# A change to a kernel

A Trainium2 kernel in raw Bass for eight cores. Each change is traced through the code before it is run; then its result is given, and at the end why.

## The inputs

From the reference program:

~~~python
D_MODEL = 1024
BATCH = 8
SEQ = 2048
DEPTH = 2
PLE_DIM = 256
EPS = 1e-6
MIX_W = D_MODEL
GLA_W = MIX_W // 2
DIL_W = MIX_W - GLA_W
GLA_HEADS = 4
GLA_DV = GLA_W // GLA_HEADS
GLA_DK = GLA_DV // 2
GLA_QK = GLA_HEADS * GLA_DK
GLA_LOWRANK = 16
GLA_TAU = 16.0
GLA_CHUNK = 16
DIL_HD = 64
DIL_HEADS = DIL_W // DIL_HD
DIL_PATTERNS = ((128, 1), (512, 4), (2048, 16))
BAND = 128
BLK = 128
REL_BUCKETS = 32
REL_MAX_DIST = 2048
D_FF = 4 * D_MODEL
NEG = -1e30
IN_SIZES = (GLA_QK, GLA_QK, GLA_W, GLA_W, GLA_LOWRANK, DIL_W, DIL_W, DIL_W)
IN_W = sum(IN_SIZES)
IN_SPLITS = tuple(int(c) for c in np.cumsum(IN_SIZES)[:-1])
def setup_inputs(seed: int = 0) -> dict:
    key = jax.random.key(seed)
    ks = jax.random.split(key, 20)
    nrm = lambda k, shape, s: jax.random.normal(k, shape, jnp.float32) * s
    gain = lambda k, shape: 1.0 + 0.05 * jax.random.normal(k, shape, jnp.float32)
    return {
        "x": nrm(ks[0], (BATCH, SEQ, D_MODEL), 1.0),
        "p": nrm(ks[1], (DEPTH, BATCH, SEQ, PLE_DIM), 1.0),
        "w_in": nrm(ks[2], (DEPTH, D_MODEL, IN_W), D_MODEL ** -0.5),
        "w_gla_a2": nrm(ks[3], (DEPTH, GLA_LOWRANK, GLA_QK), GLA_LOWRANK ** -0.5),
        "b_gla_a": nrm(ks[4], (DEPTH, GLA_QK), 0.1),
        "gla_norm_g": gain(ks[5], (DEPTH, GLA_DV)),
        "w_out": nrm(ks[6], (DEPTH, MIX_W, D_MODEL), MIX_W ** -0.5),
        "rel_bias": nrm(ks[7], (REL_BUCKETS, DIL_HEADS), 0.1),
        "pre_mix_g": gain(ks[8], (DEPTH, D_MODEL)),
        "post_mix_g": gain(ks[9], (DEPTH, D_MODEL)),
        "pre_mlp_g": gain(ks[10], (DEPTH, D_MODEL)),
        "post_mlp_g": gain(ks[11], (DEPTH, D_MODEL)),
        "w_mlp_in": nrm(ks[12], (DEPTH, D_MODEL, D_FF), D_MODEL ** -0.5),
        "w_mlp_out": nrm(ks[13], (DEPTH, D_FF, D_MODEL), D_FF ** -0.5),
        "w_ple_gate": nrm(ks[14], (DEPTH, D_MODEL, D_MODEL), D_MODEL ** -0.5),
        "w_ple_proj": nrm(ks[15], (DEPTH, PLE_DIM, D_MODEL), PLE_DIM ** -0.5),
    }
~~~

## The kernel

This version passes the check below. Parts that the changes do not touch are left out, as marked.

~~~python
import numpy as np
import concourse.bass as bass
import concourse.mybir as mybir
from concourse.bass_utils import run_bass_kernel_spmd
F32 = mybir.dt.float32
BF16 = mybir.dt.bfloat16
ALU = mybir.AluOpType
AF = mybir.ActivationFunctionType
SEQ = 2048
D = 1024
DEPTH = 2
IN_W = 3088
EPS = 1e-6
VROW = 768
LOADS_A = (("gv", 16), ("dq", 16), ("out", 16)) + tuple(("mlp%d" % i, 16) for i in range(16)) + (("gate", 16),)
LOADS_B = (("dk", 16), ("out", 16)) + tuple(("mlp%d" % i, 16) for i in range(16)) + (("gate", 16),)
def _load_value(loads, layer, name):
    total = sum(n for _, n in loads)
    upto = 0
    for nm, n in loads:
        upto += n
        if nm == name:
            return layer * total + upto
    raise KeyError(name)
def val_a(layer, name):
    return _load_value(LOADS_A, layer, name)
def val_b(layer, name):
    return _load_value(LOADS_B, layer, name)
NVD = 6
RES16 = [4 * (rho % 4) + rho // 4 for rho in range(16)]
def _att_doubles():
    stages = [(hh, m, 4) for hh in range(2) for m in range(4)]
    for hh in range(2):
        for c in range(4):
            if c > 0:
                kinds = [0, 1, 3, 2]
            elif hh == 0:
                kinds = [0, 1, 3]
            else:
                kinds = [1, 0, 3]
            stages += [(hh, c, kind) for kind in kinds]
    return [(stages[2 * j], stages[2 * j + 1]) for j in range(len(stages) // 2)]
DOUBLES = _att_doubles()
NDB = len(DOUBLES)
N16 = 4
def _unit_first(hh, c, kind):
    return kind != 4 and kind == (0 if (c > 0 or hh == 0) else 1)
def _unit_ends(hh, c, kind):
    return kind == (2 if c > 0 else 3)
UNIT_END = [j for hh in range(2) for c in range(4) for j, d in enumerate(DOUBLES)
            if any(s[0] == hh and s[1] == c and _unit_ends(*s) for s in d)]
PROJ_AT = [1, 3, 5, 7, 9, 11, 13, 15]
def _t5_bucket_np(dist):
    dist = np.asarray(dist, np.int64)
    d = np.maximum(dist, 1).astype(np.float32)
    large = 16 + (np.log(d / np.float32(16)) / np.float32(np.log(128.0)) * np.float32(16)).astype(np.int32)
    large = np.minimum(large, 31)
    return np.where(dist < 16, dist, large).astype(np.int64)
def _bias_tables():
# ... lines 60 to 63 left out
    i4 = np.array([4 * a + b for b in range(4) for a in range(32)])
    for (dil, prev, order) in [(1, True, i1), (1, False, i1), (4, True, i4), (4, False, i4), (16, False, np.arange(128))]:
        if prev:
            j = q + 128 - k
# ... lines 68 to 74 left out
def build(n_layers=DEPTH):
    nc = bass.Bass("TRN2", target_bir_lowering=False)
    def din(name, shape):
        return nc.dram_tensor(name, shape, F32, kind="ExternalInput").ap()
# ... lines 79 to 93 left out
    bias_d = din("bias_tab", [128, 5 * 8 * 128])
    ident_d = din("ident", [128, 128])
    caus_d = din("caus", [128, 128])
    out_d = nc.dram_tensor("out", [SEQ, D], F32, kind="ExternalOutput").ap()
    hs_d = nc.dram_tensor("h_between", [SEQ, D], F32).ap()
    vs_d = nc.dram_tensor("v_natural", [SEQ, VROW], BF16).ap()
    sb = nc.alloc_sbuf_tensor
    h = sb("h", [128, 16, D], F32)
    h_base = nc.sbuf_base - 16 * D * 4
    ident = sb("ident_sb", [128, 128], BF16)
    caus = sb("caus_sb", [128, 128], F32)
    onesf = sb("onesf", [128, 128], F32)
    gcols = sb("gcols", [128, DEPTH, 2, 8], F32)
    negb = sb("negb", [128, DEPTH, 2], F32)
    gng = sb("gng", [128, DEPTH], F32)
    ss = sb("ss", [128, 16], F32)
    sq = sb("sq", [128, 16], F32)
    rstd = sb("rstd", [128, 16], F32)
    epsc = sb("epsc", [128, 2], F32)
    junk = sb("junk", [128, D], BF16)
    xs = [sb("xs%d" % j, [128, D], BF16) for j in range(2)]
    tmp4 = sb("tmp4", [128, D], F32)
    tmp4_base = nc.sbuf_base - D * 4
    gbc = sb("gbc", [128, 1, D], F32)
    wbV = nc.alloc_sbuf_tensor_at("wbV", [128, 8, 512], BF16, offset=tmp4_base)
    Vn = nc.alloc_sbuf_tensor_at("Vn", [128, 2, 3, 16, 192], BF16, offset=h_base)
    biasM = nc.alloc_sbuf_tensor_at("biasM", [128, 5, 8, 128], BF16, offset=h_base + 36864)
    e16 = nc.alloc_sbuf_tensor_at("e16", [128, 2, SEQ], BF16, offset=h_base + 36864 + 10240)
    wbA = sb("wbA", [128, 8, 512], BF16)
    wbB = sb("wbB", [128, 8, 512], BF16)
    wbs = (wbA, wbB)
    ARENA = 112 * 1024
    arena = sb("arena", [128, ARENA], mybir.dt.uint8)
    base = nc.sbuf_base - ARENA
    base = base - base % 32
    cur = [base]
    def at(name, shape, dt):
        size = (4 if dt == F32 else 2)
        for n in shape[1:]:
            size *= n
        t = nc.alloc_sbuf_tensor_at(name, shape, dt, offset=cur[0])
        cur[0] += (size + 31) // 32 * 32
        assert cur[0] <= base + ARENA, (name, cur[0] - base)
        return t
    xnT = at("xnT", [128, 8, SEQ], BF16)
    mixT = at("mixT", [128, 8, SEQ], BF16)
    inner = cur[0]
    glrT = at("glrT", [128, SEQ], BF16)
    wa2 = at("wa2", [128, 256], BF16)
    qgz = at("qgz", [128, 2, SEQ], BF16)
# ... lines 144 to 172 left out
    PP = [nc.alloc_psum_tensor("pp%d" % i, [128, 1024], F32) for i in range(4)]
    def bank(i):
        return PP[i // 2][:, (i % 2) * 512:(i % 2) * 512 + 512]
    def bank_bf(i):
        return bank(i).bitcast(BF16).rearrange("p (a b) -> p a b", b=128)
    def S(name):
        return nc.alloc_semaphore(name)
    d_ident, d_caus, d_small, d_wa2, d_gbc, d_out = S("d_ident"), S("d_caus"), S("d_small"), S("d_wa2"), S("d_gbc"), S("d_out")
    d_x = [S("d_x%d" % g) for g in range(4)]
    d_wA, d_wB, d_wB0, d_wB1 = S("d_wA"), S("d_wB"), S("d_wB0"), S("d_wB1")
    d_wV, d_bias, d_vst, d_hs, d_pbf, d_wpp = S("d_wV"), S("d_bias"), S("d_vst"), S("d_hs"), S("d_pbf"), S("d_wpp")
    d_v = [S("d_v0"), S("d_v1")]
    d_h = [S("d_h%d" % t) for t in range(16)]
    p_tr, p_glr, p_gx, p_gq, p_gk, p_gv, p_kgT = S("p_tr"), S("p_glr"), S("p_gx"), S("p_gq"), S("p_gk"), S("p_gv"), S("p_kgT")
    p_att, p_kv, p_o, p_ssq, p_gg = S("p_att"), S("p_kv"), S("p_o"), S("p_ssq"), S("p_gg")
    p_v, p_dqk, p_qk, p_pv, p_unit, p_out = S("p_v"), S("p_dqk"), S("p_qk"), S("p_pv"), S("p_unit"), S("p_out")
    p_m1, p_m2, p_ptr, p_gate, p_proj = S("p_m1"), S("p_m2"), S("p_ptr"), S("p_gate"), S("p_proj")
    a_nss, a_nsq, a_xs, a_glr, a_e1, a_ln = S("a_nss"), S("a_nsq"), S("a_xs"), S("a_glr"), S("a_e1"), S("a_ln")
    a_Eq, a_t1, a_cc, a_alast, a_kg, a_gv, a_Sb = S("a_Eq"), S("a_t1"), S("a_cc"), S("a_alast"), S("a_kg"), S("a_gv"), S("a_Sb")
    a_osb, a_osq, a_oln, a_oex, a_silu = S("a_osb"), S("a_osq"), S("a_oln"), S("a_oex"), S("a_silu")
    a_exp, a_rln, a_rex = S("a_exp"), S("a_rln"), S("a_rex")
    a_ess, a_esq, a_hsq, a_fb, a_pT, a_hT, a_sg = S("a_ess"), S("a_esq"), S("a_hsq"), S("a_fb"), S("a_pT"), S("a_hT"), S("a_sg")
    v_init, v_nrc, v_xT, v_zero, v_scan, v_sub, v_qg = S("v_init"), S("v_nrc"), S("v_xT"), S("v_zero"), S("v_scan"), S("v_sub"), S("v_qg")
    v_kd, v_kgT, v_S0, v_Sf, v_att, v_orn, v_gmix = S("v_kd"), S("v_kgT"), S("v_S0"), S("v_Sf"), S("v_att"), S("v_orn"), S("v_gmix")
    v_one, v_vst, v_dq, v_dk, v_amix = S("v_one"), S("v_vst"), S("v_dq"), S("v_dk"), S("v_amix")
    v_erc, v_est, v_h, v_hid, v_hc, v_sgm, v_ple = S("v_erc"), S("v_est"), S("v_h"), S("v_hid"), S("v_hc"), S("v_sgm"), S("v_ple")
    def n_tr(l, u):
        return l * 48 + u + 1
    def query1(par, hh, nb):
        v = qT[64 * hh:64 * hh + 64, par, (nb // 4) * 512:(nb // 4) * 512 + 512].rearrange("p (r a) -> p r a", a=32)
        return v[:, :, 8 * (nb % 4):8 * (nb % 4) + 8]
    def query4(par, hh, c, r):
        return qT[64 * hh:64 * hh + 64, par, c * 512 + r * 128:c * 512 + (r + 1) * 128]
    def query16(par, hh, rho):
        v = qT[64 * hh:64 * hh + 64, par, :].rearrange("p (c q) -> p c q", c=4)
        return v[:, :, 32 * rho:32 * rho + 32]
    def mm_acc(ps, lhs_list, rhs_list):
        n = len(lhs_list)
        for i in range(n):
            ins = nc.tensor.matmul(ps, lhsT=lhs_list[i], rhs=rhs_list[i], start=(i == 0), stop=(i == n - 1))
        return ins
    def pe():
        nc.tensor.wait_ge(d_ident, 16)
        nc.tensor.wait_ge(v_init, 3)
        def front(l):
            def values(t):
                if t == 0:
                    nc.tensor.wait_ge(d_wV, 16 * (l + 1))
                    if l > 0:
                        nc.tensor.wait_ge(a_sg, l * 32)
                nc.tensor.wait_ge(v_xT, l * 32 + t + 1)
                if l * 16 + t >= 4:
                    nc.tensor.wait_ge(v_vst, l * 16 + t - 3)
                mm_acc(bank(t % 4), [xnT[:, dc, t * 128:(t + 1) * 128] for dc in range(8)],
                       [wbV[:, dc, :] for dc in range(8)]).then_inc(p_v, 1)
# ... lines 228 to 232 left out
        def transposes(l, u0, nt):
            for i in range(nt):
# ... lines 235 to 249 left out
                for dc in range(8):
                    ins = nc.tensor.transpose(out=pt[:, dc, :], in_=xs[j][:, dc * 128:(dc + 1) * 128], identity=ident[:, :])
                ins.then_inc(p_tr, 1)
        def gla(l):
            nc.tensor.wait_ge(v_zero, 2 * l + 2)
# ... lines 255 to 264 left out
            for pr in range(2):
                g = l * 2 + pr
                tile_gv = [0]
                def gv_tile():
                    t = tile_gv[0]
                    tile_gv[0] += 1
                    k = g * 16 + t
                    if t > 0:
                        nc.tensor.wait_ge(a_gv, k)
                    elif pr == 1:
                        nc.tensor.wait_ge(v_Sf, g * 16)
                    mm_acc(bank(7)[:, 0:256], [xnT[:, dc, t * 128:(t + 1) * 128] for dc in range(8)],
                           [wbA[:, dc, pr * 256:(pr + 1) * 256] for dc in range(8)]).then_inc(p_gv, 1)
                nc.tensor.wait_ge(d_wB0, 32 * (g + 1))
                for half in range(2):
                    tgs = (2 * half, 2 * half + 1)
                    for tg in tgs:
                        s_ = tg % 2
# ... lines 283 to 288 left out
                        nc.tensor.matmul(bank(s_), lhsT=wa2[:, pr * 128:(pr + 1) * 128], rhs=glrT[:, tg * 512:(tg + 1) * 512],
                                         start=True, stop=True).then_inc(p_gx, 1)
                    gv_tile()
                    for tg in tgs:
# ... lines 293 to 311 left out
                    for tg in tgs:
# ... lines 313 to 320 left out
                        for ch in range(4):
                            ins = nc.tensor.transpose(out=pt[:, ch, :], in_=kgT[:, s_, ch * 128:(ch + 1) * 128],
                                                      identity=ident[:, :])
                        ins.then_inc(p_kgT, 1)
                    for _ in range(2):
                        gv_tile()
                def chunk_a(n):
                    a2 = n % 2
                    csl = slice(n * 128, (n + 1) * 128)
                    nc.tensor.wait_ge(v_kd, g * 4 + n // 4 + 1)
                    nc.tensor.wait_ge(v_qg, 2 * (g * 4 + n // 4 + 1))
# ... lines 332 to 335 left out
                    for hh in range(2):
                        ins = nc.tensor.matmul(bank(2 + a2)[:, hh * 128:(hh + 1) * 128], lhsT=kdT[:, csl], rhs=qgz[:, hh, csl],
                                               start=True, stop=True, skip_group_check=True)
                    ins.then_inc(p_att, 1)
                    nc.tensor.wait_ge(a_kg, g * 4 + 4)
                    nc.tensor.wait_ge(a_gv, g * 16 + 16)
                    if n >= 2:
                        nc.tensor.wait_ge(v_Sf, g * 16 + n - 1)
                    nc.tensor.matmul(bank(6 + a2)[:, 0:256], lhsT=kg[:, n, :], rhs=gv[:, n, :], start=True,
                                     stop=True).then_inc(p_kv, 1)
                def chunk_b(n):
                    a2 = n % 2
                    csl = slice(n * 128, (n + 1) * 128)
                    nc.tensor.wait_ge(v_att, g * 16 + n + 1)
                    if n == 0:
# ... lines 351 to 356 left out
                    for hh in range(2):
                        ob = bank(4 + hh)[:, (n % 4) * 128:(n % 4 + 1) * 128]
                        nc.tensor.matmul(ob, lhsT=gv[:, n, hh * 128:(hh + 1) * 128], rhs=attm[:, a2, hh, :],
                                         start=True, stop=False, skip_group_check=True)
                        nc.tensor.matmul(ob, lhsT=Sb[:, n % 3, hh * 128:(hh + 1) * 128], rhs=qgz[:, hh, csl],
                                         start=False, stop=True, skip_group_check=True).then_inc(p_o, 1)
                def epi_ssq(tg):
                    for hh in range(2):
                        k = g * 8 + tg * 2 + hh
                        nc.tensor.wait_ge(a_osq, k + 1)
                        if tg == 0:
                            nc.tensor.wait_ge(a_e1, g * 4 + 4)
                        else:
                            nc.tensor.wait_ge(a_silu, k - 1)
                        nc.tensor.matmul(bank(hh), lhsT=onesf[:, :], rhs=scr[:, hh, 1, :], start=True,
                                         stop=True).then_inc(p_ssq, 1)
                def epi_gg(tg):
                    nc.tensor.wait_ge(d_wB1, 16 * (5 * l + 1 + 2 * (pr + 1)))
                    for hh in range(2):
                        k = g * 8 + tg * 2 + hh
                        nc.tensor.wait_ge(a_oln, k + 1)
                        mm_acc(bank(hh), [wbB[:, dc, (2 + hh) * 128:(3 + hh) * 128] for dc in range(8)],
                               [xnT[:, dc, tg * 512:(tg + 1) * 512] for dc in range(8)]).then_inc(p_gg, 1)
# ... lines 380 to 390 left out
                epi_gg(3)
        def dilated(l):
            nc.tensor.wait_ge(a_silu, (l * 2 + 2) * 8)
            nc.tensor.wait_ge(a_osb, (l * 2 + 2) * 8)
            nc.tensor.wait_ge(v_Sf, (l * 2 + 2) * 16)
            nc.tensor.wait_ge(d_wA, val_a(l, "dq"))
            nc.tensor.wait_ge(d_wB, val_b(l, "dk"))
            def project(pr, j):
                n = (l * 4 + pr) * 8 + j
                tsl = slice((j // 2) * 512, (j // 2 + 1) * 512)
                if n >= 2 and j % 2 == 0:
                    nc.tensor.wait_ge(v_dq, n // 2)
                elif n >= 2:
                    nc.tensor.wait_ge(v_dk, 3 * (n // 2))
                mm_acc(bank(6 + j % 2), [wbs[j % 2][:, dc, pr * 128:(pr + 1) * 128] for dc in range(8)],
                       [xnT[:, dc, tsl] for dc in range(8)]).then_inc(p_dqk, 1)
            def logits(pr, j):
                b = l * 4 + pr
                par = b % 2
                g = b * NDB + j
                if g >= 2:
                    nc.tensor.wait_ge(a_exp, g - 1)
                if j == 0:
                    nc.tensor.wait_ge(v_dq, (b + 1) * 4)
                    nc.tensor.wait_ge(v_dk, (b + 1) * 12)
                for half in range(2):
                    hh, c, kind = DOUBLES[j][half]
                    lb = bank(2 * (g % 2) + half)
                    lo = 128 if (kind == 0 and c == 0) else 0
                    head = 2 * pr + hh
                    nc.tensor.matmul(lb[:, lo:512], lhsT=ident[:, :],
                                     rhs=biasM[:, kind, head, :].unsqueeze(1).to_broadcast([128, (512 - lo) // 128, 128]),
                                     start=True, stop=False, skip_group_check=True)
                    for i in range(lo // 128, 4):
                        if kind == 4:
                            kt, kb, qs = kT16, RES16[4 * c + i], query16(par, hh, 4 * c + i)
                        elif kind < 2:
                            kt, kb, qs = kT1, 4 * c + i - 1 + kind, query1(par, hh, 4 * c + i)
                        else:
                            kt, kb, qs = kT4, 4 * (c - 3 + kind) + i, query4(par, hh, c, i)
                        ks = kt[64 * hh:64 * hh + 64, par, kb * 128:(kb + 1) * 128]
                        ins = nc.tensor.matmul(lb[:, i * 128:(i + 1) * 128], lhsT=ks, rhs=qs, start=False, stop=(i == 3),
                                               skip_group_check=True)
                ins.then_inc(p_qk, 1)
            def weighted(pr, j):
                b = l * 4 + pr
                n = b * (NDB - N16) + j - N16
                if j == N16:
                    nc.tensor.wait_ge(d_v[pr % 2], NVD * 16 * (l * 2 + pr // 2 + 1))
                nc.tensor.wait_ge(a_exp, b * NDB + j + 1)
                for half in range(2):
                    hh, c, kind = DOUBLES[j][half]
                    k = b * 8 + hh * 4 + c
                    ob = bank(4 + k % 2)
                    first = _unit_first(hh, c, kind)
                    if first and k >= 2:
                        nc.tensor.wait_ge(v_amix, k - 1)
                    for i in range(1 if (kind == 0 and c == 0) else 0, 4):
                        if kind < 2:
                            vt = Vn[:, pr % 2, 0, 4 * c + i - 1 + kind, 64 * hh:64 * hh + 128]
                            oc = ob.rearrange("p (r a) -> p r a", a=32)[:, :, 8 * i:8 * i + 8]
                        else:
                            vt = Vn[:, pr % 2, 1, 4 * (c - 3 + kind) + i, 64 * hh:64 * hh + 128]
                            oc = ob[:, i * 128:(i + 1) * 128]
                        ins = nc.tensor.matmul(oc, lhsT=vt, rhs=ebf[:, n % 3, half * 512 + i * 128:half * 512 + (i + 1) * 128],
                                               start=first, stop=False, skip_group_check=True)
                        first = False
                    if half == 1:
                        ins.then_inc(p_pv, 1)
                    if _unit_ends(hh, c, kind):
                        for rho in range(16):
                            ins = nc.tensor.matmul(ob[:, 32 * rho:32 * rho + 32], lhsT=Vn[:, pr % 2, 2, RES16[rho], 64 * hh:64 * hh + 128],
                                                   rhs=e16[:, hh, rho * 128 + 32 * c:rho * 128 + 32 * c + 32],
                                                   start=False, stop=(rho == 15), skip_group_check=True)
                        ins.then_inc(p_unit, 1)
            for j in range(8):
                project(0, j)
            nc.tensor.wait_ge(d_bias, 16 * (l + 1))
            for pr in range(4):
                for j in range(NDB):
                    logits(pr, j)
                    if j > N16:
                        weighted(pr, j - 1)
                    elif j == 0 and pr > 0:
                        weighted(pr - 1, NDB - 1)
                    if pr < 3 and j in PROJ_AT:
                        project(pr + 1, PROJ_AT.index(j))
            weighted(3, NDB - 1)
        def out_proj(l):
            nc.tensor.wait_ge(d_wA, val_a(l, "out"))
            nc.tensor.wait_ge(d_wB, val_b(l, "out"))
            nc.tensor.wait_ge(v_amix, (l * 4 + 4) * 8)
            nc.tensor.wait_ge(v_gmix, (l * 2 + 2) * 8)
            for t in range(16):
                pp = PP[t % 2]
                if t >= 2:
                    nc.tensor.wait_ge(v_est, l * 32 + t - 1)
                for nb_ in range(2):
                    for kc in range(8):
                        ins = nc.tensor.matmul(pp[:, nb_ * 512:(nb_ + 1) * 512], lhsT=mixT[:, kc, t * 128:(t + 1) * 128],
                                               rhs=wbs[nb_][:, kc, :], start=(kc == 0), stop=(kc == 7))
                ins.then_inc(p_out, 1)
        def mlp(l):
            def up(hf):
# ... lines 495 to 512 left out
            def down(hf):
                nc.tensor.wait_ge(v_hid, (l * 2 + hf + 1) * 64)
                for cb in range(8):
# ... lines 516 to 522 left out
                    for g4 in range(2):
# ... lines 524 to 527 left out
                        for tt in range(4):
                            t = g4 * 4 + tt
                            ins = mm_acc(bank(b)[:, tt * 128:(tt + 1) * 128], [hidT[:, fc, t * 128:(t + 1) * 128] for fc in range(32)],
                                         [wv[:, fc, :] for fc in range(32)])
                        ins.then_inc(p_m2, 1)
            transposes(l, 16, 8)
            up(0)
# ... lines 535 to 538 left out
        def ple(l):
# ... lines 540 to 542 left out
            for t in range(16):
# ... lines 544 to 546 left out
                for kc in range(2):
                    ins = nc.tensor.transpose(out=pt[:, kc, :], in_=pbf[:, t, kc * 128:(kc + 1) * 128], identity=ident[:, :])
                ins.then_inc(p_ptr, 1)
            for hf in range(2):
                transposes(l, 32 + 8 * hf, 8)
# ... lines 552 to 580 left out
    def act():
        act_ = nc.scalar.activation
        nc.scalar.wait_ge(v_init, 3)
        def norm(l, u0, t0, nt, q):
            for i in range(nt):
# ... lines 586 to 593 left out
                if l * 32 + u0 + i > 0:
                    nc.scalar.wait_ge(a_nss, l * 32 + u0 + i)
                    if l > 0 or u0 > 0:
                        nc.scalar.wait_ge(a_ess, l * 32 + (16 if u0 > 0 else 0))
                act_(out=junk[:, :], in_=h[:, t, :], func=AF.Square, accum_out=ss[:, t:t + 1]).then_inc(a_nss, 1)
            nc.scalar.wait_ge(a_nss, l * 32 + u0 + nt)
            act_(out=sq[:, t0:t0 + nt], in_=ss[:, t0:t0 + nt], func=AF.Sqrt, scale=1.0 / D, bias=epsc[:, 0:1]).then_inc(a_nsq, 1)
            nc.scalar.wait_ge(v_nrc, l * 3 + q + 1)
            for i in range(nt):
# ... lines 603 to 609 left out
        def gla(l):
# ... lines 611 to 613 left out
            for pr in range(2):
                g = l * 2 + pr
                tile_gv = [0]
                def gv_copy():
                    t = tile_gv[0]
                    tile_gv[0] += 1
                    nc.scalar.wait_ge(p_gv, g * 16 + t + 1)
                    nc.scalar.copy(out=gv[:, t, :], in_=bank(7)[:, 0:256]).then_inc(a_gv, 1)
# ... lines 622 to 624 left out
                for half in range(2):
# ... lines 626 to 634 left out
                    for tg in tgs:
                        s_ = tg % 2
                        nc.scalar.wait_ge(a_e1, g * 4 + tg + 1)
                        act_(out=scr[:, s_, 0, :], in_=scr[:, s_, 0, :], func=AF.Ln, scale=1.0, bias=epsc[:, 1:2]).then_inc(a_ln, 1)
                    gv_copy()
                    for tg in tgs:
                        s_ = tg % 2
                        nc.scalar.wait_ge(v_scan, 4 * (g * 4 + tg + 1))
                        act_(out=scr[:, s_, 2, :], in_=scr[:, s_, 1, :], func=AF.Exp, scale=-1.0 / 16.0).then_inc(a_Eq, 1)
                    gv_copy()
                    for tg in tgs:
                        s_ = tg % 2
                        nc.scalar.wait_ge(v_sub, g * 4 + tg + 1)
                        act_(out=scr[:, s_, 0, :], in_=scr[:, s_, 0, :], func=AF.Exp, scale=1.0 / 16.0).then_inc(a_t1, 1)
                    gv_copy()
                    for tg in tgs:
                        s_ = tg % 2
                        nc.scalar.wait_ge(a_Eq, g * 4 + tg + 1)
                        act_(out=scr[:, s_, 1, :], in_=scr[:, s_, 1, :], func=AF.Exp, scale=1.0 / 16.0).then_inc(a_cc, 1)
                    gv_copy()
                    for tg in tgs:
# ... lines 656 to 665 left out
                def state(n):
                    nc.scalar.wait_ge(v_Sf, g * 16 + n + 1)
                    if n >= 2:
                        nc.scalar.wait_ge(p_o, g * 32 + 2 * (n - 1))
                    elif n == 1 and pr == 1:
                        nc.scalar.wait_ge(p_o, g * 32)
                    nc.scalar.copy(out=Sb[:, (n + 1) % 3, :], in_=Sf[:, :]).then_inc(a_Sb, 1)
                def epi_copy(tg):
                    for hh in range(2):
                        k = g * 8 + tg * 2 + hh
                        nc.scalar.wait_ge(p_o, g * 32 + 8 * (tg + 1))
                        if tg == 0:
                            nc.scalar.wait_ge(v_kgT, g * 4 + 4)
                        else:
                            nc.scalar.wait_ge(v_gmix, k - 1)
                        nc.scalar.copy(out=scr[:, hh, 0, :], in_=bank(4 + hh)).then_inc(a_osb, 1)
                def epi_square(tg):
                    for hh in range(2):
                        k = g * 8 + tg * 2 + hh
                        nc.scalar.wait_ge(a_osb, k + 1)
                        act_(out=scr[:, hh, 1, :], in_=scr[:, hh, 0, :], func=AF.Square).then_inc(a_osq, 1)
                def epi_ln(tg):
                    for hh in range(2):
                        k = g * 8 + tg * 2 + hh
                        nc.scalar.wait_ge(p_ssq, k + 1)
                        act_(out=scr[:, hh, 1, :], in_=bank(hh), func=AF.Ln, scale=1.0 / 128.0, bias=epsc[:, 0:1]).then_inc(a_oln, 1)
                def epi_exp(tg):
                    for hh in range(2):
                        k = g * 8 + tg * 2 + hh
                        nc.scalar.wait_ge(a_oln, k + 1)
                        act_(out=scr[:, hh, 1, :], in_=scr[:, hh, 1, :], func=AF.Exp, scale=-0.5).then_inc(a_oex, 1)
                def epi_silu(tg):
                    for hh in range(2):
                        k = g * 8 + tg * 2 + hh
                        nc.scalar.wait_ge(p_gg, k + 1)
                        act_(out=scr[:, hh, 2, :], in_=bank(hh), func=AF.Silu).then_inc(a_silu, 1)
                state(0)
                for n in range(16):
# ... lines 704 to 706 left out
                    if tg >= 0 and n % 4 == 0:
                        epi_square(tg)
                    if tg >= 0 and n % 4 == 1:
                        epi_ln(tg)
                        epi_exp(tg)
                    if tg >= 0 and n % 4 == 3:
                        epi_silu(tg)
                    if n % 4 == 3:
                        epi_copy(n // 4)
                epi_square(3)
                epi_ln(3)
                epi_exp(3)
                epi_silu(3)
        def dilated(l):
            nc.scalar.wait_ge(v_gmix, (l * 2 + 2) * 8)
            nc.scalar.wait_ge(p_o, (l * 2 + 2) * 32)
            def exponential(pr, j):
                b = l * 4 + pr
                g = b * NDB + j
                hh, c, kind = DOUBLES[j][0]
                lo = 128 if (kind == 0 and c == 0) else 0
                nc.scalar.wait_ge(p_qk, g + 1)
                if kind == 4:
                    if b > 0:
                        nc.scalar.wait_ge(p_unit, (b - 1) * 8 + 4 * hh + 4)
                    dst = e16[:, hh, c * 512:c * 512 + 1024]
                else:
                    n = b * (NDB - N16) + j - N16
                    if n >= 3:
                        nc.scalar.wait_ge(p_pv, n - 2)
                    dst = ebf[:, n % 3, :]
                act_(out=dst[:, lo:1024], in_=PP[g % 2][:, lo:1024], func=AF.Exp).then_inc(a_exp, 1)
            def inverse(pr, unit):
                k = (l * 4 + pr) * 8 + unit
                hh = unit // 4
                up = slice(64 * hh, 64 * hh + 64)
                sp_ = slice(64 * (1 - hh), 64 * (1 - hh) + 64)
                nc.scalar.wait_ge(p_unit, k + 1)
                if k >= 2:
                    nc.scalar.wait_ge(v_amix, k - 1)
                act_(out=rs[up, k % 2, :], in_=bank(4 + k % 2)[sp_, :], func=AF.Ln).then_inc(a_rln, 1)
                nc.scalar.wait_ge(a_rln, k + 1)
                act_(out=rs[up, k % 2, :], in_=rs[up, k % 2, :], func=AF.Exp, scale=-1.0).then_inc(a_rex, 1)
            for pr in range(4):
                for j in range(NDB):
                    exponential(pr, j)
                    if j - 2 in UNIT_END:
                        inverse(pr, UNIT_END.index(j - 2))
                    if j == 1 and pr > 0:
                        inverse(pr - 1, 7)
            inverse(3, 7)
        def epilogue(src, l, i, t):
            nc.scalar.wait_ge(a_nss, l * 32 + (16 if i < 16 else 32))
            if l * 32 + i > 0:
                nc.scalar.wait_ge(a_ess, l * 32 + i)
            act_(out=junk[:, :], in_=src, func=AF.Square, accum_out=ss[:, t:t + 1]).then_inc(a_ess, 1)
            nc.scalar.wait_ge(a_ess, l * 32 + i + 1)
            act_(out=sq[:, t:t + 1], in_=ss[:, t:t + 1], func=AF.Sqrt, scale=1.0 / D, bias=epsc[:, 0:1]).then_inc(a_esq, 1)
        def out_proj(l):
            nc.scalar.wait_ge(v_nrc, l * 3 + 1)
            for t in range(16):
                nc.scalar.wait_ge(p_out, l * 16 + t + 1)
                epilogue(PP[t % 2][:, :], l, t, t)
        def mlp(l):
            def up(hf):
                for fb in range(8):
                    for q in range(8):
# ... lines 774 to 780 left out
                        if hf == 1 and q == 0 and fb > 0:
                            nc.scalar.wait_ge(v_h, l * 32 + 16 + fb)
                        act_(out=sqr[:, b % 2, :], in_=bank(b), func=AF.Square).then_inc(a_hsq, 1)
                    if hf == 1:
                        epilogue(fbuf[:, fb, :], l, 16 + fb, fb)
            def down(hf):
                for cb in range(8):
                    for g4 in range(2):
                        k = (l * 2 + hf) * 16 + cb * 2 + g4
                        nc.scalar.wait_ge(p_m2, k + 1)
                        if hf == 0 and cb == 0 and g4 == 0:
                            nc.scalar.wait_ge(p_out, l * 16 + 16)
                        if hf == 1 and cb == 0:
                            nc.scalar.wait_ge(v_h, l * 32 + 16 + (4 if g4 == 0 else 8))
                        nc.scalar.copy(out=fbuf[:, g4 * 4:(g4 + 1) * 4, cb * 128:(cb + 1) * 128],
                                       in_=bank(4 + g4).rearrange("p (t c) -> p t c", c=128)).then_inc(a_fb, 1)
# ... lines 797 to 806 left out
        def ple(l):
# ... lines 808 to 811 left out
            for hf in range(2):
# ... lines 813 to 818 left out
                for t8 in range(8):
                    t = 8 * hf + t8
                    for nb_ in range(2):
                        k = (l * 16 + t) * 2 + nb_
                        nc.scalar.wait_ge(p_gate, k + 1)
                        if t > 0:
                            nc.scalar.wait_ge(v_ple, k - 1)
                        act_(out=sgm[:, nb_, :], in_=bank((t % 2) * 2 + nb_), func=AF.Sigmoid).then_inc(a_sg, 1)
        for l in range(n_layers):
            norm(l, 0, 0, 16, 0)
# ... lines 829 to 833 left out
    def dve():
# ... lines 835 to 840 left out
        def values(l, t):
            nc.vector.wait_ge(p_v, l * 16 + t + 1)
            v.tensor_copy(out=Vst[:, t, :].rearrange("p (i o e) -> p i o e", o=3, e=64)[:, :, 0:3:2, :],
                          in_=bank(t % 4).rearrange("p (i o e) -> p i o e", o=2, e=64)).then_inc(v_vst, 1)
        def norm(l, u0, t0, nt, q, gcol):
            nc.vector.wait_ge(a_nsq, l * 3 + q + 1)
            v.reciprocal(out=rstd[:, t0:t0 + nt], in_=sq[:, t0:t0 + nt]).then_inc(v_nrc, 1)
            for i in range(nt):
                u = u0 + i
                c0 = (u if u0 == 0 else i) * 128
                dst = xnT if u0 == 0 else x2T
                if u0 == 0 and i > 0:
                    values(l, i - 1)
                nc.vector.wait_ge(p_tr, n_tr(l, u))
                v.tensor_tensor(out=dst[:, :, c0:c0 + 128], in0=bank_bf(6 + u % 2),
                                in1=gcol.unsqueeze(2).to_broadcast([128, 8, 128]), op=ALU.mult).then_inc(v_xT, 1)
        def gla(l):
            if l > 0:
# ... lines 859 to 861 left out
            for pr in range(2):
# ... lines 863 to 867 left out
                for half in range(2):
                    tgs = (2 * half, 2 * half + 1)
                    for tg in tgs:
# ... lines 871 to 874 left out
                        for ch in range(4):
                            csl = slice(ch * 128, (ch + 1) * 128)
                            v.tensor_tensor_scan(out=scr[:, s_, 1, csl], data0=onesf[:, :], data1=scr[:, s_, 0, csl], initial=0.0,
                                                 op0=ALU.mult, op1=ALU.add).then_inc(v_scan, 1)
                    for tg in tgs:
                        s_ = tg % 2
                        cc3 = scr[:, s_, 1, :].rearrange("p (a b) -> p a b", b=128)
                        nc.vector.wait_ge(v_scan, 4 * (g * 4 + tg + 1))
                        v.tensor_tensor(out=scr[:, s_, 0, :].rearrange("p (a b) -> p a b", b=128), in0=cc3,
                                        in1=cc3[:, :, 127:128].to_broadcast([128, 4, 128]), op=ALU.subtract).then_inc(v_sub, 1)
                    for tg in tgs:
                        s_ = tg % 2
# ... lines 887 to 889 left out
                        for hh in range(2):
                            ps_ = slice(hh * 64, hh * 64 + 64)
                            v.scalar_tensor_tensor(out=qgz[ps_, hh, tsl], in0=bank(2 + s_)[ps_, :], scalar=0.125,
                                                   in1=scr[ps_, s_, 2, :], op0=ALU.mult, op1=ALU.mult).then_inc(v_qg, 1)
                    for tg in tgs:
                        s_ = tg % 2
                        tsl = slice(tg * 512, (tg + 1) * 512)
                        nc.vector.wait_ge(a_cc, g * 4 + tg + 1)
                        nc.vector.wait_ge(p_gk, g * 4 + tg + 1)
                        v.tensor_tensor(out=kdT[:, tsl], in0=bank(4 + s_), in1=scr[:, s_, 1, :], op=ALU.mult).then_inc(v_kd, 1)
                    for tg in tgs:
                        s_ = tg % 2
                        nc.vector.wait_ge(a_t1, g * 4 + tg + 1)
                        if half > 0:
                            nc.vector.wait_ge(p_kgT, g * 4 + tg - 1)
                        v.tensor_tensor(out=kgT[:, s_, :], in0=bank(4 + s_), in1=scr[:, s_, 0, :], op=ALU.mult).then_inc(v_kgT, 1)
                v.memset(Sf[:, :], 0.0).then_inc(v_S0, 1)
                v.memset(Sb[:, 0, :], 0.0).then_inc(v_S0, 1)
                def chunk_a(n):
# ... lines 909 to 912 left out
                    v.tensor_tensor(out=attm[:, a2, :, :], in0=bank(2 + a2)[:, 0:256].rearrange("p (a b) -> p a b", b=128),
                                    in1=caus[:, :].unsqueeze(1).to_broadcast([128, 2, 128]), op=ALU.mult).then_inc(v_att, 1)
                    nc.vector.wait_ge(p_kv, g * 16 + n + 1)
                    nc.vector.wait_ge(a_alast, g * 4 + 4)
# ... lines 917 to 921 left out
                    v.scalar_tensor_tensor(out=Sf[:, :], in0=Sf[:, :], scalar=alast[:, n:n + 1], in1=bank(6 + a2)[:, 0:256],
                                           op0=ALU.mult, op1=ALU.add).then_inc(v_Sf, 1)
                def epi_norm(tg):
                    for hh in range(2):
                        k = g * 8 + tg * 2 + hh
                        nc.vector.wait_ge(a_oex, k + 1)
                        v.tensor_tensor(out=scr[:, hh, 0, :], in0=scr[:, hh, 0, :], in1=scr[:, hh, 1, :],
                                        op=ALU.mult).then_inc(v_orn, 1)
                def epi_mix(tg):
                    tsl = slice(tg * 512, (tg + 1) * 512)
                    nc.vector.wait_ge(d_vst, 64 * (l + 1))
                    for hh in range(2):
                        k = g * 8 + tg * 2 + hh
                        nc.vector.wait_ge(a_silu, k + 1)
                        nc.vector.wait_ge(v_orn, k + 1)
                        v.scalar_tensor_tensor(out=mixT[:, 2 * pr + hh, tsl], in0=scr[:, hh, 0, :], scalar=gng[:, l:l + 1],
                                               in1=scr[:, hh, 2, :], op0=ALU.mult, op1=ALU.mult).then_inc(v_gmix, 1)
# ... lines 939 to 951 left out
        def dilated(l):
            nc.vector.wait_ge(p_o, (l * 2 + 2) * 32)
            nc.vector.wait_ge(v_gmix, (l * 2 + 2) * 8)
            nc.vector.wait_ge(a_Sb, (l * 2 + 2) * 16)
            def project(pr, j):
                b = l * 4 + pr
                n = b * 8 + j
                tsl = slice((j // 2) * 512, (j // 2 + 1) * 512)
                nc.vector.wait_ge(p_dqk, n + 1)
                src = bank(6 + j % 2)
                if j % 2 == 0:
                    v.tensor_scalar(out=qT[:, b % 2, tsl].rearrange("p (r b a) -> p r b a", b=4, r=4),
                                    in0=src.rearrange("p (a b r) -> p r b a", b=4, r=4), scalar1=0.125, scalar2=None,
                                    op0=ALU.mult).then_inc(v_dq, 1)
                else:
                    c = j // 2
                    v.tensor_copy(out=kT16[:, b % 2, :].rearrange("p (s i) -> p s i", s=16)[:, :, 32 * c:32 * c + 32],
                                  in_=src.rearrange("p (a s) -> p s a", s=16)).then_inc(v_dk, 1)
                    v.tensor_copy(out=kT1[:, b % 2, tsl], in_=src).then_inc(v_dk, 1)
                    v.tensor_copy(out=kT4[:, b % 2, tsl].rearrange("p (r i) -> p r i", r=4),
                                  in_=src.rearrange("p (i r) -> p r i", r=4)).then_inc(v_dk, 1)
            def mix(pr, unit):
                k = (l * 4 + pr) * 8 + unit
                hh, c = unit // 4, unit % 4
                up = slice(64 * hh, 64 * hh + 64)
                nc.vector.wait_ge(a_rex, k + 1)
                v.tensor_tensor(out=mixT[up, 4 + pr, c * 512:(c + 1) * 512].rearrange("p (a b r) -> p r b a", b=4, r=4),
                                in0=bank(4 + k % 2)[up, :].rearrange("p (r b a) -> p r b a", b=4, r=4),
                                in1=rs[up, k % 2, :].rearrange("p (r b a) -> p r b a", b=4, r=4), op=ALU.mult).then_inc(v_amix, 1)
            for j in range(8):
                project(0, j)
            for pr in range(4):
                for j in range(NDB):
                    if pr < 3 and j in PROJ_AT:
                        project(pr + 1, PROJ_AT.index(j))
                    if j - 2 in UNIT_END:
                        mix(pr, UNIT_END.index(j - 2))
                    if j == 1 and pr > 0:
                        mix(pr - 1, 7)
            mix(3, 7)
        def epilogue(src, l, i, t):
            k = l * 32 + i
            nc.vector.wait_ge(a_esq, k + 1)
            v.reciprocal(out=rstd[:, t:t + 1], in_=sq[:, t:t + 1]).then_inc(v_erc, 1)
            nc.vector.wait_ge(v_erc, k + 1)
            if k > 0:
                nc.vector.wait_ge(v_h, k)
            if i < 16:
                nc.vector.wait_ge(d_h[t], 16 * (l + 1))
            v.scalar_tensor_tensor(out=tmp4[:, :], in0=src, scalar=rstd[:, t:t + 1], in1=gbc[:, 0, :], op0=ALU.mult,
                                   op1=ALU.mult).then_inc(v_est, 1)
            nc.vector.wait_ge(v_est, k + 1)
            v.tensor_tensor(out=h[:, t, :], in0=h[:, t, :], in1=tmp4[:, :], op=ALU.add).then_inc(v_h, 1)
        def out_proj(l):
            nc.vector.wait_ge(d_gbc, 16 * (2 * l + 1))
            if l > 0:
                nc.vector.wait_ge(v_hid, l * 128)
            for t in range(16):
                epilogue(PP[t % 2][:, :], l, t, t)
        def mlp(l):
            def up(hf):
# ... lines 1013 to 1034 left out
        def ple(l):
            nc.vector.wait_ge(a_xs, (l + 1) * 32)
            for hf in range(2):
# ... lines 1038 to 1043 left out
                for t8 in range(8):
                    t = 8 * hf + t8
                    for nb_ in range(2):
                        k = (l * 16 + t) * 2 + nb_
                        csl = slice(nb_ * 512, (nb_ + 1) * 512)
                        nc.vector.wait_ge(a_sg, k + 1)
                        nc.vector.wait_ge(p_proj, k + 1)
                        v.tensor_tensor(out=sgm[:, nb_, :], in0=bank(4 + t % 2), in1=sgm[:, nb_, :], op=ALU.mult).then_inc(v_sgm, 1)
                        nc.vector.wait_ge(v_sgm, k + 1)
                        v.tensor_tensor(out=h[:, t, csl], in0=h[:, t, csl], in1=sgm[:, nb_, :], op=ALU.add).then_inc(v_ple, 1)
        for l in range(n_layers):
            if l > 0:
# ... lines 1056 to 1065 left out
    def pool():
        dma = nc.gpsimd.dma_start
        def cols(w_ap, c0, n):
            return w_ap[:, c0:c0 + n].rearrange("(kc p) c -> p kc c", p=128)
        def gla_first(l):
            if l > 0:
                nc.gpsimd.wait_ge(p_gate, l * 32)
            dma(out=wbB[:, :, 256:384], in_=cols(w_in_d[l], 1536, 128)).then_inc(d_wB1, 16)
            dma(out=wbB[:, :, 0:128], in_=cols(w_in_d[l], 0, 128)).then_inc(d_wB0, 16)
            dma(out=wbB[:, :, 128:256], in_=cols(w_in_d[l], 256, 128)).then_inc(d_wB0, 16)
            dma(out=wbA[:, :, :], in_=cols(w_in_d[l], 512, 512)).then_inc(d_wA, 16)
        dma(out=ident[:, :], in_=ident_d).then_inc(d_ident, 16)
        dma(out=wbV[:, :, :], in_=cols(w_in_d[0], 2576, 512)).then_inc(d_wV, 16)
        gla_first(0)
        for l in range(n_layers):
# ... lines 1081 to 1084 left out
            if l > 0:
                nc.gpsimd.wait_ge(d_hs, 256 * l)
            dma(out=biasM[:, :, :, :], in_=bias_d.rearrange("p (k h q) -> p k h q", k=5, h=8)).then_inc(d_bias, 16)
            for pr in range(2):
                g = l * 2 + pr
# ... lines 1090 to 1193 left out
_CONST = {}
def _consts():
    if not _CONST:
        kinds = _bias_tables()
        _CONST['idx'] = np.stack([k[0] for k in kinds], 0)
        _CONST['valid'] = np.stack([k[1] for k in kinds], 0)
        _CONST['ident'] = np.eye(128, dtype=np.float32)
        kk = np.arange(128)
        _CONST['caus'] = (kk[:, None] <= kk[None, :]).astype(np.float32)
    return _CONST
# ... lines 1204 to 1228 left out
~~~

## The check

Each version is built for the chip and then run in the instruction-level simulator with its race detector on. The run must end, and the outputs must be finite and agree with the reference within bounds. A version can fail by a data race, a semaphore race, a deadlock, NaN or inf, wrong values, a read of memory that it has not written, or a refusal by the build. The simulator fills memory that was never written with NaN and refuses most reads of bytes that still belong to an earlier tile.

## Change 1, to the kernel above

~~~diff
--- before.py
+++ after.py
@@ -119,6 +119,7 @@
     Vn = nc.alloc_sbuf_tensor_at("Vn", [128, 2, 3, 16, 192], BF16, offset=h_base)
     biasM = nc.alloc_sbuf_tensor_at("biasM", [128, 5, 8, 128], BF16, offset=h_base + 36864)
     e16 = nc.alloc_sbuf_tensor_at("e16", [128, 2, SEQ], BF16, offset=h_base + 36864 + 10240)
+    lgb = nc.alloc_sbuf_tensor_at("lgb", [128, 2, 1024], F32, offset=h_base + 36864 + 10240 + 8192)
     wbA = sb("wbA", [128, 8, 512], BF16)
     wbB = sb("wbB", [128, 8, 512], BF16)
     wbs = (wbA, wbB)
@@ -194,6 +195,7 @@
     a_ess, a_esq, a_hsq, a_fb, a_pT, a_hT, a_sg = S("a_ess"), S("a_esq"), S("a_hsq"), S("a_fb"), S("a_pT"), S("a_hT"), S("a_sg")
     v_init, v_nrc, v_xT, v_zero, v_scan, v_sub, v_qg = S("v_init"), S("v_nrc"), S("v_xT"), S("v_zero"), S("v_scan"), S("v_sub"), S("v_qg")
     v_kd, v_kgT, v_S0, v_Sf, v_att, v_orn, v_gmix = S("v_kd"), S("v_kgT"), S("v_S0"), S("v_Sf"), S("v_att"), S("v_orn"), S("v_gmix")
+    v_lgb = S("v_lgb")
     v_one, v_vst, v_dq, v_dk, v_amix = S("v_one"), S("v_vst"), S("v_dq"), S("v_dk"), S("v_amix")
     v_erc, v_est, v_h, v_hid, v_hc, v_sgm, v_ple = S("v_erc"), S("v_est"), S("v_h"), S("v_hid"), S("v_hc"), S("v_sgm"), S("v_ple")
     def n_tr(l, u):
@@ -409,7 +411,7 @@
                 par = b % 2
                 g = b * NDB + j
                 if g >= 2:
-                    nc.tensor.wait_ge(a_exp, g - 1)
+                    nc.tensor.wait_ge(v_lgb, g - 1)
                 if j == 0:
                     nc.tensor.wait_ge(v_dq, (b + 1) * 4)
                     nc.tensor.wait_ge(v_dk, (b + 1) * 12)
@@ -417,10 +419,6 @@
                     hh, c, kind = DOUBLES[j][half]
                     lb = bank(2 * (g % 2) + half)
                     lo = 128 if (kind == 0 and c == 0) else 0
-                    head = 2 * pr + hh
-                    nc.tensor.matmul(lb[:, lo:512], lhsT=ident[:, :],
-                                     rhs=biasM[:, kind, head, :].unsqueeze(1).to_broadcast([128, (512 - lo) // 128, 128]),
-                                     start=True, stop=False, skip_group_check=True)
                     for i in range(lo // 128, 4):
                         if kind == 4:
                             kt, kb, qs = kT16, RES16[4 * c + i], query16(par, hh, 4 * c + i)
@@ -429,7 +427,7 @@
                         else:
                             kt, kb, qs = kT4, 4 * (c - 3 + kind) + i, query4(par, hh, c, i)
                         ks = kt[64 * hh:64 * hh + 64, par, kb * 128:(kb + 1) * 128]
-                        ins = nc.tensor.matmul(lb[:, i * 128:(i + 1) * 128], lhsT=ks, rhs=qs, start=False, stop=(i == 3),
+                        ins = nc.tensor.matmul(lb[:, i * 128:(i + 1) * 128], lhsT=ks, rhs=qs, start=True, stop=True,
                                                skip_group_check=True)
                 ins.then_inc(p_qk, 1)
             def weighted(pr, j):
@@ -465,7 +463,6 @@
                         ins.then_inc(p_unit, 1)
             for j in range(8):
                 project(0, j)
-            nc.tensor.wait_ge(d_bias, 16 * (l + 1))
             for pr in range(4):
                 for j in range(NDB):
                     logits(pr, j)
@@ -725,7 +722,7 @@
                 g = b * NDB + j
                 hh, c, kind = DOUBLES[j][0]
                 lo = 128 if (kind == 0 and c == 0) else 0
-                nc.scalar.wait_ge(p_qk, g + 1)
+                nc.scalar.wait_ge(v_lgb, g + 1)
                 if kind == 4:
                     if b > 0:
                         nc.scalar.wait_ge(p_unit, (b - 1) * 8 + 4 * hh + 4)
@@ -735,7 +732,7 @@
                     if n >= 3:
                         nc.scalar.wait_ge(p_pv, n - 2)
                     dst = ebf[:, n % 3, :]
-                act_(out=dst[:, lo:1024], in_=PP[g % 2][:, lo:1024], func=AF.Exp).then_inc(a_exp, 1)
+                act_(out=dst[:, lo:1024], in_=lgb[:, g % 2, lo:1024], func=AF.Exp).then_inc(a_exp, 1)
             def inverse(pr, unit):
                 k = (l * 4 + pr) * 8 + unit
                 hh = unit // 4
@@ -970,6 +967,26 @@
                     v.tensor_copy(out=kT1[:, b % 2, tsl], in_=src).then_inc(v_dk, 1)
                     v.tensor_copy(out=kT4[:, b % 2, tsl].rearrange("p (r i) -> p r i", r=4),
                                   in_=src.rearrange("p (i r) -> p r i", r=4)).then_inc(v_dk, 1)
+            def biased(pr, j):
+                g = (l * 4 + pr) * NDB + j
+                nc.vector.wait_ge(p_qk, g + 1)
+                if g >= 2:
+                    nc.vector.wait_ge(a_exp, g - 1)
+                if DOUBLES[j][0][2] == 4:
+                    v.tensor_tensor(out=lgb[:, g % 2, :].rearrange("p (i q) -> p i q", q=128),
+                                    in0=PP[g % 2][:, :].rearrange("p (i q) -> p i q", q=128),
+                                    in1=biasM[:, 4, 2 * pr + DOUBLES[j][0][0], :].unsqueeze(1).to_broadcast([128, 8, 128]),
+                                    op=ALU.add).then_inc(v_lgb, 1)
+                else:
+                    for half in range(2):
+                        hh, c, kind = DOUBLES[j][half]
+                        lo = 128 if (kind == 0 and c == 0) else 0
+                        csl = slice(512 * half + lo, 512 * half + 512)
+                        ins = v.tensor_tensor(out=lgb[:, g % 2, csl].rearrange("p (i q) -> p i q", q=128),
+                                              in0=PP[g % 2][:, csl].rearrange("p (i q) -> p i q", q=128),
+                                              in1=biasM[:, kind, 2 * pr + hh, :].unsqueeze(1).to_broadcast([128, (512 - lo) // 128, 128]),
+                                              op=ALU.add)
+                    ins.then_inc(v_lgb, 1)
             def mix(pr, unit):
                 k = (l * 4 + pr) * 8 + unit
                 hh, c = unit // 4, unit % 4
@@ -980,13 +997,15 @@
                                 in1=rs[up, k % 2, :].rearrange("p (r b a) -> p r b a", b=4, r=4), op=ALU.mult).then_inc(v_amix, 1)
             for j in range(8):
                 project(0, j)
+            nc.vector.wait_ge(d_bias, 16 * (l + 1))
             for pr in range(4):
                 for j in range(NDB):
-                    if pr < 3 and j in PROJ_AT:
-                        project(pr + 1, PROJ_AT.index(j))
-                    if j - 2 in UNIT_END:
-                        mix(pr, UNIT_END.index(j - 2))
-                    if j == 1 and pr > 0:
+                    biased(pr, j)
+                    if pr < 3 and j - 1 in PROJ_AT:
+                        project(pr + 1, PROJ_AT.index(j - 1))
+                    if j - 3 in UNIT_END:
+                        mix(pr, UNIT_END.index(j - 3))
+                    if j == 2 and pr > 0:
                         mix(pr - 1, 7)
             mix(3, 7)
         def epilogue(src, l, i, t):
~~~

### Trace

1. Hunks in order:
- `lgb` is [128, 2, 1024] F32 at `h_base + 36864 + 10240 + 8192`.
- The semaphore `v_lgb` is new.
- PE `logits`: the slot wait changes from `a_exp` to `v_lgb`, the bias matmul goes, and the key matmuls become `start=True, stop=True`. The PE wait on `d_bias` goes.
- ACT `exponential`: the wait changes from `p_qk` to `v_lgb`, and the input from `PP[g % 2]` to `lgb[:, g % 2]`.
- DVE: a new `biased` reads PP and biasM, writes lgb and increments `v_lgb`.
- DVE loop: a `d_bias` wait is added, `biased` comes first, `project` moves to `j - 1`, `mix` to `j - 3`, and the previous pair's unit 7 to `j == 2`.

2. Space of `lgb`. Vn is 2·3·16·192·2 = 36864 bytes, biasM is 10240, e16 is 8192, and lgb is 2·1024·4 = 8192. The end is 63488, and h has 16·1024·4 = 65536. It fits, over bytes 55296 to 63487, which are h rows 13 to 15.

3. Does the first write of lgb meet older accesses to h? In layer 0, ACT reads h in `norm`, and DVE comes later through `a_nsq` and `p_tr`. In layer 1, the pool queue runs `nc.gpsimd.wait_ge(d_hs, 256 * l)` before the bias DMA, and DVE now waits `d_bias, 16 * (l + 1)`. That orders the store of h before lgb. The reload of h (semaphores `d_h`) is in left-out lines. Its guard for rows 13 to 15, and for biasM's rows now that DVE reads them, cannot be judged.

4. Operands of `biased`. There is one PSUM input (PP, fp32), one SBUF input (biasM, bf16) and an fp32 output in SBUF. The Trainium skill's PSUM page allows VectorE at most one tensor input from PSUM, so this is legal. All start at partition 0. Kind-4 doubles are j=0..3 with the same hh in both halves, so one bias tile over 8 blocks is right.

5. Are all columns that Exp reads written? Kind 0 with c=0 occurs at j=4 and j=12, both times as half 0. There `biased` writes 128:512 and 512:1024, and Exp reads 128:1024. Only the second half increments, but the DVE queue is strict FIFO, so that increment follows the first half's work.

6. PSUM flags. Each 128-column block is now a group of its own. A `start=True` clears bits over the bank but not data, and nothing accumulates afterwards. Values stay whole.

7. PP and lgb recycling. PE at g waits `v_lgb >= g - 1`, which is biased(g-2) done reading PP[g%2]. DVE at g waits `a_exp >= g - 1`, which is Exp(g-2) done with lgb[g%2]. Exp(g) waits `v_lgb >= g + 1`. At g=0 and 1 the slots are fresh, and at g=2 both waits are 1. The removed `p_qk` wait on ACT is carried through DVE's `p_qk, g + 1`. The removed PE `d_bias` wait served the bias matmul, which is gone.

8. The doubles by hand. There are 8 kind-4 stages plus 15 per hh, so 38 stages and NDB = 19, with j from 0 to 18. Unit ends: (0,c0,3) at j=5, (0,c1,2) at 7, c2 at 9, c3 at 11; then hh=1: c0 at 12, c1 at 14, c2 at 16, c3 at 18. `UNIT_END = [5, 7, 9, 11, 12, 14, 16, 18]`.

9. Does the shifted `mix` loop still emit every unit? The old form, `j - 2 in UNIT_END`, gave j = 7, 9, 11, 13, 14, 16, 18 for units 0 to 6, with unit 7 at the next pair's j=1. The new `if j - 3 in UNIT_END` gives j = 8, 10, 12, 14, 15, 17 for units 0 to 5. Unit 6 would need j = 19, outside `range(NDB)`. The other lines emit only unit 7: `mix(pr - 1, 7)` and `mix(3, 7)`. So `mix(pr, 6)` is never issued, for any pr.

10. `project` under the same test: PROJ_AT ends at 15, so `j - 1` reaches it at j=16. All eight are emitted. PE's project at j=5 needs DVE's first one, which comes at j=2, so it flows.

11. Pair 0 run by hand. PE waits `v_amix, k - 1` at each unit's first double. Unit 2 starts in half 1 of j=7, in weighted(0,7) after logits(0,8); it needs mix(0,0), issued after biased(0,8). Available. Unit 3 starts at j=9 and needs mix 1 at DVE j=10, after logits(10). Unit 4 starts at 11 with mix 2 at 12; unit 5 at 13 with mix 3 at 14; unit 6 at 15 with mix 4 at 15; unit 7 at 17 with mix 5 at 17. All are reachable. `v_amix` ends pair 0's loop at 6.

12. Pair 1. ACT's inverse(0,7) waits `v_amix >= 6`, met. DVE at j=2 issues mix(0,7), bringing `v_amix` to 7. PE in weighted(1,4), k=8, waits 7: met. PE at j=6 issues logits(1,6), then weighted(1,5). Half 0 there ends unit k=8. Half 1 is (0, c1, kind 0), k=9 and first, so PE runs `nc.tensor.wait_ge(v_amix, k - 1)` with value 8. The count is 7.

13. Who can supply the eighth increment? The next one is mix(1,0), at DVE j=8, after biased(1,7) and biased(1,8). biased(1,7) has g = 26 and waits `p_qk >= 27`. PE has issued logits only through g = 25, so `p_qk` stops at 26, and logits(1,7) sits behind the blocked wait in PE's own stream. PE waits for DVE and DVE waits for PE. With mix(0,6) the count would have been 8 here; its absence closes the cycle.

14. Does anything fail sooner? Unit 8 overwrites bank 4, which held unit 6, but no instruction reads it in between, since that mix does not exist. mix(0,7) uses bank 5, so no conflict arises. mixT's missing unit-6 block would matter only in `out_proj`, which comes later.

15. Weighing. The hang in layer 0, pair 1, at weighted(1,5) follows from printed lines and holds on every schedule. The unseen h reload guards come later in time. The forecast is a deadlock: PE on `v_amix` 8, DVE on `p_qk` 27.

Verdict before the run: it deadlocks (chance of passing: 3 in 100).

### Result

The version deadlocked.

~~~text
DeadlockException: Deadlock detected!
simulate(): machine quiescent with 5 timeline(s) still parked — deadlock:
  Core 0: PE waits for DVE, DVE waits for PE.
  Core 0: PE is stuck at I-2325 (EventSemaphore, just before kernel.py:453): v_amix (Sem208) is 7 and must be >= 8. DVE I-24396 (TensorTensor, kernel.py:995) would add 1, but comes 13 instructions after I-24383, where DVE is stuck; 48 more instructions would add to it.
  Core 0: DVE is stuck at I-24383 (EventSemaphore, just before kernel.py:985): p_qk (Sem152) is 26 and must be >= 27. PE I-2338 (Matmult, kernel.py:430) would add 1, but comes 13 instructions after I-2325, where PE is stuck; 125 more instructions would add to it.
  Core 0: SP is stuck at I-27404 (EventSemaphore, just before kernel.py:1184): p_unit (Sem154) is 9 and must be >= 16. PE I-2386 (Matmult, kernel.py:460) would add 1, but comes 61 instructions after I-2325, where PE is stuck; 54 more instructions would add to it.
  Core 0: ACT is stuck at I-20631 (EventSemaphore, just before kernel.py:735): v_lgb (Sem203) is 26 and must be >= 27. DVE I-24386 (TensorTensor, kernel.py:985) would add 1, but comes 3 instructions after I-24383, where DVE is stuck; 125 more instructions would add to it.
  Core 0: PL is stuck at I-27186 (EventSemaphore, just before kernel.py:1125): p_dqk (Sem151) is 19 and must be >= 32. PE I-2356 (Matmult, kernel.py:214) would add 1, but comes 31 instructions after I-2325, where PE is stuck; 44 more instructions would add to it.
~~~

## Trying a fix

Steps 9, 12 and 13 already found this fault. PE stands at v_amix 7 of 8, DVE at p_qk 26 of 27, because `if j - 3 in UNIT_END` never issues mix(pr, 6). A repair must issue it in order, between units 5 and 7; here it is put at j == NDB - 1, its old place.

~~~diff
--- before.py
+++ after.py
@@ -1006,4 +1006,6 @@
                     if j - 3 in UNIT_END:
                         mix(pr, UNIT_END.index(j - 3))
+                    if j == NDB - 1:
+                        mix(pr, 6)
                     if j == 2 and pr > 0:
                         mix(pr - 1, 7)
~~~

Each pair now adds 8 to v_amix, in unit order. At j=18, mix(pr, 6) follows biased(18), and ACT issues inverse(pr, 6) right after exponential(18), so its a_rex wait is reachable; weighted(1, 5) then finds 8. The risk is what the deadlock hid: the left-out reload of h over the upper rows that lgb shares, whose guard may come too early. If that reload waits for the last p_unit, lgb is finished by then, which seems the likelier case. Chance of passing: 72 in 100.

The patched version passed the check.

The run confirms that the version ends with agreeing outputs in the simulator; it was not run on a chip. The patch cures the fault: it restores the missing `mix(pr, 6)` and its `mixT` block. Unit 6 is mixed at j = 18, as in the kernel before the change, and the rest of the shift stays. What the forecast says of the h reload's guard is a guess at left-out lines.

## Why change 1 failed

The rule comes from the code: an in-order PE stream may wait only for a `v_amix` count that DVE can reach from matmuls already issued. Before the change, `j - 2 in UNIT_END` met unit 6 on the last trip, j = 18, and the `j == 1` line took the previous pair's unit 7, with `mix(3, 7)` after the loop for the last pair, so each pair gave eight counts. On a chip the same in-order queues and unsatisfiable waits would hang (not run).

The trace in hindsight. The forecast was right, with the right cause. Step 9 decided it; steps 12 and 13 turned that into the exact stuck values.

Step 14 is false in saying of bank 4 "no instruction reads it in between". ACT's `inverse(0, 6)` reads it with `in_=bank(4 + k % 2)[sp_, :]`. The overwrite is still ordered: PE's wait for 7 is met by `mix(0, 7)`, which waits `a_rex` >= 8, after that read.

Step 3 left the h reload guards open, in left-out lines; the patched version's pass settles them for the simulator only.

To carry over. When a software-pipelined loop's consumer is shifted by one trip, list the last trips and check that each unit whose shifted trip falls past the end is still emitted: on the last trip, in the next pair's trips or after the loop. Then count the semaphore at the next pair's first waits.
